# A change to a kernel

A Trainium2 kernel in raw Bass. Each change is traced through the code before it is run; then its result is given, and at the end why.

## The inputs

From the reference program:

~~~python
D_MODEL = 1024
BATCH = 1
SEQ = 512
DEPTH = 1
DEC_BATCH = 1
DEC_SEQ = 1024
PAST_LEN = 128
D_MIX = D_MODEL
A_WIDTH = D_MIX // 2
B_WIDTH = D_MIX - A_WIDTH
CHUNK = 128
A_HEADS = 4
A_HEAD_DIM = A_WIDTH // A_HEADS
POOL_WINDOWS = (2, 4, 8, 16)
B_GROUPS = len(POOL_WINDOWS)
B_GROUP_DIM = B_WIDTH // B_GROUPS
N_GROUPS = 4
EXPERTS_PER_GROUP = 8
N_EXPERTS = N_GROUPS * EXPERTS_PER_GROUP
TOP_K = 2
D_EXPERT = D_MODEL // 2
ROW_BLOCK = 128
N_MOD = 6
LN_EPS = 1e-5
ALPHA = (2.0 * DEPTH) ** 0.25
BETA = (8.0 * DEPTH) ** -0.25
kernel_name = "hybrid_sgu_pool_hmoe_encoder"
_drawn_inputs = setup_inputs
def setup_inputs(seed: int = 0) -> dict:
    key = jax.random.key(seed)
    ks = jax.random.split(key, 26)
    L = DEPTH
    def nrm(k, shape, s):
        return jax.random.normal(k, shape, jnp.float32) * s
    return {
        "x_prompt": nrm(ks[0], (BATCH, SEQ, D_MODEL), 1.0),
        "x_sample": nrm(ks[1], (DEC_BATCH, DEC_SEQ, D_MODEL), 1.0),
        "c_prompt": nrm(ks[2], (BATCH, D_MODEL), 1.0),
        "c_sample": nrm(ks[3], (DEC_BATCH, D_MODEL), 1.0),
        "w_ada": nrm(ks[4], (L, D_MODEL, N_MOD * D_MODEL), D_MODEL ** -0.5),
        "b_ada": nrm(ks[5], (L, N_MOD * D_MODEL), 0.02),
        "w_in": nrm(ks[6], (L, D_MODEL, 2 * A_WIDTH + B_WIDTH), D_MODEL ** -0.5),
        "v_norm_g": 1.0 + nrm(ks[7], (L, A_WIDTH), 0.02),
        "v_norm_b": nrm(ks[8], (L, A_WIDTH), 0.02),
        "w_spatial": nrm(ks[9], (L, A_HEADS, CHUNK, CHUNK), CHUNK ** -0.5),
        "b_spatial": 1.0 + nrm(ks[10], (L, A_HEADS, CHUNK), 0.1),
        "w_pool": nrm(ks[11], (L, B_GROUPS, B_GROUP_DIM, B_GROUP_DIM), B_GROUP_DIM ** -0.5),
        "pool_scale": 1.0 + nrm(ks[12], (L, B_WIDTH), 0.1),
        "w_out": nrm(ks[13], (L, D_MIX, D_MODEL), BETA * D_MIX ** -0.5),
        "ln1_g": 1.0 + nrm(ks[14], (L, D_MODEL), 0.02),
        "ln1_b": nrm(ks[15], (L, D_MODEL), 0.02),
        "w_route_group": nrm(ks[16], (L, D_MODEL, N_GROUPS), D_MODEL ** -0.5),
        "b_route_group": nrm(ks[17], (L, N_GROUPS), 0.01),
        "w_route_expert": nrm(ks[18], (L, D_MODEL, N_EXPERTS), D_MODEL ** -0.5),
        "b_route_expert": nrm(ks[19], (L, N_GROUPS, EXPERTS_PER_GROUP), 0.01),
        "w_gate_up": nrm(ks[20], (L, N_EXPERTS, D_MODEL, 2 * D_EXPERT), D_MODEL ** -0.5),
        "w_down": nrm(ks[21], (L, N_EXPERTS, D_EXPERT, D_MODEL), BETA * D_EXPERT ** -0.5),
        "ln2_g": 1.0 + nrm(ks[22], (L, D_MODEL), 0.02),
        "ln2_b": nrm(ks[23], (L, D_MODEL), 0.02),
    }
def setup_inputs(seed=0):
    import zlib
    import numpy as np
    out = dict(_drawn_inputs(seed))
    spreads = {}
    factors = {'v_norm_g': 5.944,
     'v_norm_b': 8.0,
     'b_route_group': 20.694,
     'b_route_expert': 13.566,
     'ln2_g': 7.961,
     'ln2_b': 8.214,
     'b_spatial': 3.036,
     'pool_scale': 2.76}
    for name, (base, spread) in spreads.items():
        noise = np.random.default_rng([zlib.crc32(name.encode()), seed]).standard_normal(out[name].shape)
        drawn = base * np.exp(spread * noise) if base else spread * noise
        out[name] = __import__('jax').numpy.asarray(drawn.astype(out[name].dtype))
    for name, factor in factors.items():
        out[name] = (out[name] * factor).astype(out[name].dtype)
    return out
~~~

## The kernel

This version passes the check below. Parts that the changes do not touch are left out, as marked.

~~~python
from contextlib import ExitStack
import concourse.bass as bass
from concourse import mybir
F32 = mybir.dt.float32
F32R = mybir.dt.float32r
I32 = mybir.dt.int32
ACT = mybir.ActivationFunctionType
ALU = mybir.AluOpType
AX = mybir.AxisListType
P = 128
D = 1024
KD = D // P
SEQS = (512, 1024)
T = sum(SEQS)
NT = T // P
SEQ_TILES = ((0, SEQS[0] // P), (SEQS[0] // P, NT))
AW = D // 2
HEADS = 4
WINDOWS = (2, 4, 8, 16)
NG = 4
EPG = 8
NE = NG * EPG
DE = D // 2
KE = DE // P
NMOD = 6
EPS = 1e-5
ALPHA = 2.0 ** 0.25
PAIRS = 2 * T
MAXBLK = (PAIRS + NE * P) // P
# ... lines 30 to 40 stand in the diff
    def done(self, ins):
        ins.then_inc(self.sem, 1)
        self.n += 1
    def sync(self):
        self.eng.wait_ge(self.sem, self.base + self.n)
# ... lines 46 to 48 left out
    def enter(self, i, per):
        self.start = self.base + self.n
        self.per = per
        self.base, self.n = self.start + i * per, 0
    def leave(self, count):
        assert self.n == self.per, (self.n, self.per)
        self.base, self.n = self.start + count * self.per, 0
def encoder(nc, ins, outs):
    ctx = ExitStack()
    with ctx:
        names = []
        def sem(name):
            names.append(name)
            return ctx.enter_context(nc.semaphore(name))
        base = (nc.sbuf_base + 63) // 64 * 64
        top = nc.sbuf_usable_end
        class Region:
            def __init__(self, start):
                self.at = start
            def take(self, name, shape, dt=F32):
                n = 4
                for s in shape[1:]:
                    n *= s
                t = nc.alloc_sbuf_tensor_at(name, list(shape), dt, offset=self.at)
                self.at += (n + 31) // 32 * 32
                assert self.at <= top, (name, self.at - top)
                return t
# ... lines 76 to 80 left out
        win_h = r.take("win_h", [P, KD, 3 * AW], F32R)
        win_l = r.take("win_l", [P, KD, 3 * AW], F32R)
        r = Region(W0)
# ... lines 84 to 86 left out
        r = Region(W0)
        gu_raw = r.take("gu_raw", [P, GU_SLOTS, 2, D])
        gu_h = r.take("gu_h", [P, GU_SLOTS, 2, D], F32R)
        dn_raw = r.take("dn_raw", [P, DN_SLOTS, 2, D])
        assert r.at <= C0
# ... lines 92 to 99 stand in the diff
        x1 = r.take("x1", [P, NT, D])
        r = Region(C0)
        router_w = r.take("router_w", [P, KD, NG + NE])
        router_b = r.take("router_b", [P, NG + NE])
        C1 = r.at
        TOP0 = top // 32 * 32 - 3744
        r = Region(TOP0)
        logits = r.take("logits", [P, NT, NG + NE])
# ... lines 108 to 111 left out
        KEPT0 = r.at
        ident = r.take("ident", [P, P])
        half_neg = r.take("half_neg", [P, 1])
        r = Region(C1)
# ... lines 116 to 118 left out
        w_spT = r.take("w_spT", [P, HEADS, P])
        b_sp = r.take("b_sp", [P, HEADS])
        w_pool = r.take("w_pool", [P, len(WINDOWS), P])
        pool_s = r.take("pool_s", [P, len(WINDOWS)])
# ... lines 123 to 133 stand in the diff
        p_sb = [r.take(f"p_sb{s}", [P, AW]) for s in range(2)]
        p_old = r.take("p_old", [P, AW])
        pooledT = r.take("pooledT", [P, len(WINDOWS), P])
        v_stat = r.take("v_stat", [P, 6])
# ... lines 138 to 149 stand in the diff
        xr = r.take("xr", [P, D])
        res = r.take("res", [P, D])
# ... lines 152 to 177 left out
        both = r.take("both", [P, NT, NE])
# ... lines 179 to 184 left out
        before = r.take("before", [P, NT + 1, NE])
# ... lines 186 to 226 left out
        ps = [ctx.enter_context(nc.psum_tensor(f"bank{b}", [P, 512], F32)) for b in range(8)]
        mod_d = nc.dram_tensor("mod_rows", (2, NMOD * D), F32).ap()
# ... lines 229 to 231 left out
        x_in = (ins["x_prompt"][0], ins["x_sample"][0])
        y_out = (outs[0][0], outs[1][0])
        def x_rows(q, t):
            return x_in[q][bass.ds((t - SEQ_TILES[q][0]) * P, P), :]
        def bcast(row, n):
            return row.to_broadcast([P, n])
        w_ada = ins["w_ada"][0].rearrange("(k p) n -> p k n", p=P)
        w_in = ins["w_in"][0].rearrange("(k p) n -> p k n", p=P)
        w_out = ins["w_out"][0].rearrange("(k p) n -> p k n", p=P)
# ... lines 241 to 247 stand in the diff
            " v_normed u_made u_gelu p_made p_kept p_copied s_made a_ready aT_made aT_copied pooled"
            " pooled_copied b_made b_copied"
# ... lines 250 to 256 left out
            " y_idx y_scattered"
            " last_loaded y_loaded_0 y_loaded_1 x1_loaded_0 x1_loaded_1 y_summed f_taken f_var f_rstd f_shift f_gained f_ready"
# ... lines 259 to 265 stand in the diff
        gu_loaded = [sem(f"gu_loaded{c}") for c in range(4)]
        dn_loaded = [sem(f"dn_loaded{c}") for c in range(2)]
        def gu_slot(buf, e, c):
            n = (4 * e + c) % GU_SLOTS
            return buf[:, n, :, :] if isinstance(n, int) else buf[:, bass.ds(n, 1), :, :].rearrange("p a k n -> p (a k) n")
# ... lines 271 to 322 stand in the diff
                elif k == 0:
                    sp.wait_ge(S["p_made"], NT)
# ... lines 325 to 327 left out
            def load_mod2(q):
                for dst, m in ((g1b, 2), (sc2b, 4), (sh2b, 3)):
                    sp.dma_start(dst[:], bcast(mod_d[q:q + 1, m * D:(m + 1) * D], D)).then_inc(S["mod2_loaded"], 16)
            sp.dma_start(ln_g[:], bcast(ins["ln1_g"], D)).then_inc(S["mod2_loaded"], 16)
            sp.dma_start(ln_b[:], bcast(ins["ln1_b"], D)).then_inc(S["mod2_loaded"], 16)
            load_mod2(0)
            def second(t, q, first=False):
                if not first:
                    sp.wait_ge(S["res_ready"], t)
                sp.dma_start(xr[:], x_rows(q, t)).then_inc(S["xr_loaded"], 16)
# ... lines 338 to 353 left out
            def load_gu(e, c):
# ... lines 355 to 358 left out
                src = w_gu[e, :, 2 * c:2 * c + 2, :] if isinstance(e, int) else w_gu[bass.ds(e, 1), :, 2 * c:2 * c + 2, :].rearrange("a p k n -> p (a k) n")
                sp.dma_start(gu_slot(gu_raw, e, c), src).then_inc(gu_loaded[c], 16)
            def load_dn(e, c):
# ... lines 362 to 365 left out
                src = w_dn[e, :, 2 * c:2 * c + 2, :] if isinstance(e, int) else w_dn[bass.ds(e, 1), :, 2 * c:2 * c + 2, :].rearrange("a p k n -> p (a k) n")
                sp.dma_start(dn_slot(dn_raw, e, c), src).then_inc(dn_loaded[c], 16)
# ... lines 368 to 399 left out
            for dst, src in ((g2b[0], mod_d[0:1, 5 * D:6 * D]), (g2b[1], mod_d[1:2, 5 * D:6 * D]),
                             (ln2_g, ins["ln2_g"]), (ln2_b, ins["ln2_b"])):
                sp.dma_start(dst[:], bcast(src, D)).then_inc(S["last_loaded"], 16)
# ... lines 403 to 419 left out
        def _(pool):
# ... lines 421 to 423 left out
            nc.gpsimd.affine_select(out=ident[:], in_=ident[:], compare_op=ALU.not_equal, fill=1.0, base=0,
                                    pattern=[[-1, P]], channel_multiplier=1).then_inc(S["ident_made"], 1)
# ... lines 426 to 429 left out
            for g, w in enumerate(WINDOWS):
                h = w // 2
                for b, shift in [(bands[:, v, g, :], 0) for v in range(3)] + [(band_prev[:, g, :], -P), (band_next[:, g, :], P)]:
                    st.done(nc.gpsimd.affine_select(out=b, in_=b, compare_op=ALU.is_ge, fill=0.0, base=shift + h,
                                                    pattern=[[-1, P]], channel_multiplier=1))
# ... lines 435 to 468 stand in the diff
                pool.wait_ge(S["x1_ready"], t + 1)
# ... lines 470 to 472 left out
                st.done(nc.gpsimd.tensor_tensor(h2[:], x1[:, t, :] if isinstance(t, int) else x1[:, bass.ds(t, 1), :].rearrange("p a n -> p (a n)"), sc2b[:], ALU.mult))
                st.sync()
                nc.gpsimd.tensor_tensor(h2[:], h2[:], sh2b[:], ALU.add).then_inc(S["h2_ready"], 1)
            def plus_one(n):
                pool.wait_ge(S["mod2_loaded"], 16 * n)
                st.done(nc.gpsimd.tensor_scalar(sc2b[:], sc2b[:], 1.0, None, ALU.add))
# ... lines 479 to 544 left out
            def f_add(i, s):
# ... lines 546 to 548 left out
                nc.gpsimd.tensor_tensor(fin[s][:], r2[s][:], ln2_b[:], ALU.add).then_inc(S["f_ready"], 1)
# ... lines 550 to 555 left out
            with pool.Fori(1, NT // 2 - 1) as i:
# ... lines 557 to 559 left out
            for s in range(2):
                pool.wait_ge(S["f_gained"], NT - 1 + s)
                pool.wait_ge(S[f"f_stored_{s}"], 16 * (NT // 2 - 1))
                nc.gpsimd.tensor_tensor(fin[s][:], r2[s][:], ln2_b[:], ALU.add).then_inc(S["f_ready"], 1)
        @block.scalar
        def _(act):
            act.wait_ge(S["c_loaded"], 32)
# ... lines 567 to 584 stand in the diff
                    act.wait_ge(S["s_made"], t)
                nc.scalar.activation(v_sb[:], ps[2][:], ACT.Gelu_apprx_tanh).then_inc(S["v_gelu"], 1)
                if nxt:
                    high_x(t + 1, 1 - s)
                act.wait_ge(S["u_made"], t + 1)
                if not (isinstance(t, int) and t == 0):
                    act.wait_ge(S["a_ready"], t)
                nc.scalar.activation(u_sb[:], ps[3][:], ACT.Gelu_apprx_tanh).then_inc(S["u_gelu"], 1)
                if prev:
                    copy_aT(t - 1)
                act.wait_ge(S["p_made"], t + 1)
                if not (isinstance(t, int) and t < 2):
                    act.wait_ge(S["p_kept"], t - 1)
                nc.scalar.activation(p_sb[s][:], ps[4][:], ACT.Copy).then_inc(S["p_copied"], 1)
            def copy_aT(t):
                act.wait_ge(S["aT_made"], t + 1)
                dst = z2T[:, t, 0:4, :] if isinstance(t, int) else z2T[:, bass.ds(t, 1), 0:4, :].rearrange("p a k m -> p (a k) m")
                nc.scalar.activation(dst, ps[6][:].rearrange("p (k m) -> p k m", k=4), ACT.Copy).then_inc(S["aT_copied"], 1)
            high_x(0, 0)
            z_tile(0, 0, True, False)
            z_tile(1, 1, True, True)
            with act.Fori(1, NT // 2 - 1) as i:
                for s in range(2):
                    z_tile(2 * i + s, s, True, True)
            z_tile(NT - 2, 0, True, True)
            z_tile(NT - 1, 1, False, True)
            copy_aT(NT - 1)
# ... lines 612 to 617 stand in the diff
                    act.wait_ge(S["mix_made"], t - 1)
                src = z2T[:, t, :, :] if isinstance(t, int) else z2T[:, bass.ds(t, 1), :, :].rearrange("p a k m -> p (a k) m")
                nc.scalar.activation(z2_h[s][:], src, ACT.Copy).then_inc(S["z2_h_made"], 1)
            def normalise(t):
                act.wait_ge(S["shift_ready"], t + 1)
                nc.scalar.activation(res[:], res[:], ACT.Identity, scale=rstd[:, 0:1], bias=nmr[:, 0:1]).then_inc(S["res_normed"], 1)
# ... lines 624 to 650 left out
            def high_gu(e, c):
                act.wait_ge(gu_loaded[c], 16 * (e + 1))
                nc.scalar.activation(gu_slot(gu_h, e, c), gu_slot(gu_raw, e, c), ACT.Copy).then_inc(S["gu_split_h"], 1)
            def high_dn(e, c):
                act.wait_ge(dn_loaded[c], 16 * (e + 1))
                nc.scalar.activation(dn_slot(dn_h, e, c), dn_slot(dn_raw, e, c), ACT.Copy).then_inc(S["dn_split_h"], 1)
# ... lines 657 to 661 left out
            def high_aT(i):
                act.wait_ge(S["aT_e_made"], i + 1)
                nc.scalar.activation(aT_h[:], ps[4][:].rearrange("p (k m) -> p k m", k=KE), ACT.Copy).then_inc(S["aT_h_made"], 1)
# ... lines 665 to 708 left out
            def f_norm(t, s):
                act.wait_ge(S["f_shift"], t + 1)
                nc.scalar.activation(r2[s][:], r2[s][:], ACT.Identity, scale=rstd2[s][:, 0:1], bias=nmr2[s][:, 0:1]).then_inc(S["f_scaled"], 1)
            def store_y(t, s, q):
                act.wait_ge(S["f_ready"], t + 1)
                nc.scalar.dma_start(y_out[q][bass.ds((t - SEQ_TILES[q][0]) * P, P), :], fin[s][:]).then_inc(S[f"f_stored_{s}"], 16)
            f_norm(0, 0)
            f_norm(1, 1)
            for q, (lo, hi) in enumerate(SEQ_TILES):
                last = hi if hi < NT else NT - 2
                with act.Fori(lo // 2, last // 2) as i:
# ... lines 720 to 726 left out
        @block.vector
# ... lines 728 to 733 stand in the diff
                st.done(nv.tensor_scalar(bands[:, 0, g, :], band_prev[:, 0, :], float(h), float(w), ALU.add, ALU.min))
                st.done(nv.tensor_scalar(bands[:, 2, g, :], band_prev[:, 0, :], -1.0, float(P + h), ALU.mult, ALU.add))
# ... lines 736 to 743 left out
            for g, w in enumerate(WINDOWS):
# ... lines 745 to 747 left out
            dve.wait_ge(S["ident_made"], 1)
# ... lines 749 to 770 stand in the diff
                nv.tensor_tensor(dst, ps[6][:].rearrange("p (k m) -> p k m", k=4),
                                 pool_s[:, :, None].to_broadcast([P, 4, P]), ALU.mult).then_inc(S["b_copied"], 1)
            def pooled_copy(t):
                dve.wait_ge(S["pooled"], t + 1)
# ... lines 775 to 781 stand in the diff
                dve.wait_ge(S["v_gelu"], t + 1)
                st.done(nv.bn_stats(v_stat[:], v_sb[:]))
                st.sync_apart()
# ... lines 785 to 790 stand in the diff
                st.done(nv.tensor_tensor(v_sb[:], v_sb[:], vg[:], ALU.mult))
                st.sync()
                nv.tensor_tensor(v_sb[:], v_sb[:], vb[:], ALU.add).then_inc(S["v_normed"], 1)
                if nxt:
# ... lines 795 to 800 stand in the diff
                    dve.wait_ge(S["aT_made"], t)
                for h in range(HEADS):
                    c = slice(h * P, (h + 1) * P)
                    last = nv.scalar_tensor_tensor(a_sb[:, c], ps[5][:, c], b_sp[:, h:h + 1], u_sb[:, c], ALU.add, ALU.mult)
                last.then_inc(S["a_ready"], 1)
# ... lines 806 to 818 stand in the diff
            pooled_copy(NT - 1)
            b_out(NT - 1)
            for k in range(KD):
                dve.wait_ge(S["wout_h_made"], k + 1)
                nv.tensor_tensor(wout_l[:, k, :], wout_raw[k % 4][:], wout_h[:, k, :].bitcast(F32), ALU.subtract).then_inc(S["wout_l_made"], 1)
            def low_z(t, s):
                dve.wait_ge(S["z2_h_made"], t + 1)
                src = z2T[:, t, :, :] if isinstance(t, int) else z2T[:, bass.ds(t, 1), :, :].rearrange("p a k m -> p (a k) m")
                nv.tensor_tensor(z2_l[s][:], src, z2_h[s][:].bitcast(F32), ALU.subtract).then_inc(S["z2_l_made"], 1)
            def second(t, s):
# ... lines 829 to 836 left out
                nv.scalar_tensor_tensor(res[:], xr[:], ALPHA, res[:], ALU.mult, ALU.add).then_inc(S["res_ready"], 1)
# ... lines 838 to 843 left out
                nv.tensor_scalar(mv[:, 1:2], mv[:, 1:2], EPS, None, ALU.add).then_inc(S["var_ready"], 1)
                dve.wait_ge(S["rstd_ready"], t + 1)
                nv.scalar_tensor_tensor(nmr[:], mv[:, 0:1], -1.0, rstd[:], ALU.mult, ALU.mult).then_inc(S["shift_ready"], 1)
            def x1_out(t):
# ... lines 848 to 850 left out
                dst = x1[:, t, :] if isinstance(t, int) else x1[:, bass.ds(t, 1), :].rearrange("p a n -> p (a n)")
                nv.tensor_tensor(dst, res[:], ln_b[:], ALU.add).then_inc(S["x1_ready"], 1)
            def logits_out(t):
                dve.wait_ge(S["logit_made"], t + 1)
                dst = logits[:, t, :] if isinstance(t, int) else logits[:, bass.ds(t, 1), :].rearrange("p a n -> p (a n)")
                nv.tensor_tensor(dst, ps[6][:, 0:NG + NE], router_b[:], ALU.add).then_inc(S["logit_read"], 1)
# ... lines 857 to 871 left out
            with dve.Fori(2, NT // 2 - 1) as i:
                st.enter(i - 2, 2 * 6)
                for s in range(2):
                    norm_tile(2 * i + s, s)
            st.leave(NT // 2 - 3)
            norm_tile(NT - 2, 0, nxt=False)
            norm_tile(NT - 1, 1, nxt=False)
            logits_out(NT - 2)
# ... lines 880 to 888 stand in the diff
                step(nv.tensor_reduce(em[:], tmp, AX.X, ALU.max))
                step(nv.tensor_tensor(dst, tmp, em[:, :, None].to_broadcast([P, NT, n]), ALU.is_equal))
            step(nv.tensor_reduce(gmax[:], G, AX.X, ALU.max))
            nv.tensor_tensor(g_a[:], G, gmax[:, :, None].to_broadcast([P, NT, NG]), ALU.subtract).then_inc(S["g_shifted"], 1)
            first_max(g_b[:], g_b[:], gmax, G, NG)
            step(nv.tensor_scalar(g_b[:], g_b[:], -1.0, FAR, ALU.add, ALU.mult))
            step(nv.tensor_tensor(e2[:].rearrange("p t (g e) -> p t g e", g=NG), E.rearrange("p t (g e) -> p t g e", g=NG),
                                  g_b[:, :, :, None].to_broadcast([P, NT, NG, EPG]), ALU.add))
            step(nv.tensor_reduce(v1[:], e2[:], AX.X, ALU.max))
            first_max(oh[0][:], e_t[:], v1, e2[:], NE)
            step(nv.scalar_tensor_tensor(e2[:], oh[0][:], -2 * FAR, e2[:], ALU.mult, ALU.add))
            step(nv.tensor_reduce(v2[:], e2[:], AX.X, ALU.max))
            first_max(oh[1][:], e_t[:], v2, e2[:], NE)
            nv.tensor_tensor(both[:], oh[0][:], oh[1][:], ALU.add).then_inc(S["sel_ready"], 1)
            nv.tensor_tensor(v2[:], v2[:], v1[:], ALU.subtract).then_inc(S["top_diff"], 1)
# ... lines 904 to 969 left out
            def low_gu(e, c):
                dve.wait_ge(S["gu_split_h"], 4 * e + c + 1)
                nv.tensor_tensor(gu_slot(gu_l, e, c), gu_slot(gu_raw, e, c), gu_slot(gu_h, e, c).bitcast(F32), ALU.subtract).then_inc(S["gu_split_l"], 1)
            def low_dn(e, c):
                dve.wait_ge(S["dn_split_h"], 2 * e + c + 1)
                nv.tensor_tensor(dn_slot(dn_l, e, c), dn_slot(dn_raw, e, c), dn_slot(dn_h, e, c).bitcast(F32), ALU.subtract).then_inc(S["dn_split_l"], 1)
            def gate(i):
# ... lines 977 to 979 left out
                nv.tensor_tensor(act_a[:], ps[1][:], act_s[:], ALU.mult).then_inc(S["act_ready"], 1)
            def low_aT(i):
                dve.wait_ge(S["aT_h_made"], i + 1)
                nv.tensor_tensor(aT_l[:], ps[4][:].rearrange("p (k m) -> p k m", k=KE), aT_h[:].bitcast(F32), ALU.subtract).then_inc(S["aT_l_made"], 1)
# ... lines 984 to 1015 left out
            def f_sum(i, s, q):
# ... lines 1017 to 1025 left out
                nv.scalar_tensor_tensor(r2[s][:], x1t[s][:], ALPHA, r2[s][:], ALU.mult, ALU.add).then_inc(S["f_taken"], 1)
# ... lines 1027 to 1032 left out
                nv.tensor_scalar(mv2[s][:, 1:2], mv2[s][:, 1:2], EPS, None, ALU.add).then_inc(S["f_var"], 1)
            def f_gain(t, s):
                dve.wait_ge(S["f_scaled"], t + 1)
                nv.tensor_tensor(r2[s][:], r2[s][:], ln2_g[:], ALU.mult).then_inc(S["f_gained"], 1)
            def f_offset(t, s):
                dve.wait_ge(S["f_rstd"], t + 1)
                nv.scalar_tensor_tensor(nmr2[s][:], mv2[s][:, 0:1], -1.0, rstd2[s][:], ALU.mult, ALU.mult).then_inc(S["f_shift"], 1)
# ... lines 1040 to 1044 left out
            for q, (lo, hi) in enumerate(((1, SEQ_TILES[0][1] // 2), (SEQ_TILES[1][0] // 2, NT // 2))):
# ... lines 1046 to 1051 left out
                st.leave(hi - lo)
            f_gain(NT - 1, 1)
        @block.tensor
        def _(pe):
            mm = nc.tensor.matmul
            def three(out, lh, ll, rh, rl, start, stop):
                mm(out, lh, rh, start=start, stop=False)
                mm(out, lh, rl, start=False, stop=False)
                return mm(out, ll, rh, start=False, stop=stop)
# ... lines 1061 to 1087 stand in the diff
            def z_part(out, s, part):
                c = slice(part * AW, (part + 1) * AW)
                for k in range(KD):
                    last = three(out, hT_h[s][:, k, :], hT_l[s][:, k, :], win_h[:, k, c], win_l[:, k, c], k == 0, k == KD - 1)
                return last
            def w_pool_mm(t):
# ... lines 1094 to 1096 left out
                for g in range(4):
                    last = mm(ps[6][:, g * P:(g + 1) * P], w_pool[:, g, :], pooledT[:, g, :], start=True, stop=True)
# ... lines 1099 to 1106 left out
            def pool_mm(t, s, kind, prev, nxt, prev_src=p_old):
# ... lines 1108 to 1115 left out
                for g in range(4):
                    c = slice(g * P, (g + 1) * P)
                    last = mm(ps[7][:, c], p_sb[s][:, c], bands[:, kind, g, :], start=True, stop=not (prev or nxt))
                    if prev:
                        last = mm(ps[7][:, c], prev_src[:, c], band_prev[:, g, :], start=False, stop=not nxt)
                    if nxt:
                        last = mm(ps[7][:, c], p_sb[1 - s][:, c], band_next[:, g, :], start=False, stop=True)
                last.then_inc(S["pooled"], 1)
            def z_tile(t, s, nxt, b2, prev, edge=(1, True, True)):
                pe.wait_ge(S["hT_l_made"], t + 1)
                if not (isinstance(t, int) and t == 0):
                    pe.wait_ge(S["v_gelu"], t)
                z_part(ps[2][:], s, 1).then_inc(S["v_made"], 1)
                if nxt:
# ... lines 1130 to 1140 stand in the diff
                pe.wait_ge(S["v_normed"], t + 1)
                if not (isinstance(t, int) and t == 0):
                    pe.wait_ge(S["a_ready"], t)
# ... lines 1144 to 1154 stand in the diff
            z_tile(0, 0, True, False, False)
            z_tile(1, 1, True, False, True, first_t)
            z_tile(2, 0, True, True, True)
            z_tile(3, 1, True, True, True)
            z_tile(4, 0, True, True, True, last_t)
            z_tile(5, 1, True, True, True, first_t)
            with pe.Fori(3, NT // 2 - 1) as i:
                for s in range(2):
                    z_tile(2 * i + s, s, True, True, True)
            z_tile(NT - 2, 0, True, True, True)
# ... lines 1165 to 1217 left out
            mm(ps[1][:, 0:NT * NE], ones[:], sel, start=True, stop=True).then_inc(S["ranks_made"], 1)
# ... lines 1219 to 1235 left out
            def gate_up(i, e):
# ... lines 1237 to 1239 left out
                for c in range(4):
                    pe.wait_ge(S["gu_split_l"], 4 * e + c + 1)
                    w_h, w_l = gu_slot(gu_h, e, c), gu_slot(gu_l, e, c)
                    for b in range(2):
                        n = slice(512 * b, 512 * (b + 1))
                        for k in range(2):
                            kk = 2 * c + k
# ... lines 1247 to 1255 left out
            def down(i, e):
                pe.wait_ge(S["aT_l_made"], i + 1)
                pe.wait_ge(S["y_ready"], i + 1)
                for c in range(2):
                    pe.wait_ge(S["dn_split_l"], 2 * e + c + 1)
                    w_h, w_l = dn_slot(dn_h, e, c), dn_slot(dn_l, e, c)
                    for b in range(2):
                        n = slice(512 * b, 512 * (b + 1))
                        for k in range(2):
                            kk = 2 * c + k
# ... lines 1266 to 1304 left out
def kernel(**inputs):
# ... lines 1306 to 1309 left out
    arrays, ins = {}, {}
    for name in INPUTS:
        a = np.ascontiguousarray(inputs[name])
        arrays[f"in_{name}"] = a
        ins[name] = nc.dram_tensor(f"in_{name}", a.shape, mybir.dt.from_np(a.dtype), kind="ExternalInput").ap()
# ... lines 1315 to 1318 left out
~~~

## The check

Each version is built for the chip and then run in the instruction-level simulator with its race detector on. The run must end, and the outputs must be finite and agree with the reference within bounds. A version can fail by a data race, a semaphore race, a deadlock, NaN or inf, wrong values, a read of memory that it has not written, or a refusal by the build. The simulator fills memory that was never written with NaN and refuses most reads of bytes that still belong to an earlier tile.

## Change 1, to the kernel above

~~~diff
--- before.py
+++ after.py
@@ -30,11 +30,16 @@
 TAB = MAXBLK + 2
 NO_ROW = 4096.0
 FAR = 1e30
-ADA_N = 512
-CH = 4
 GU_SLOTS = 7
 DN_SLOTS = 4
+ADA_N = 256
 N_ADA = NMOD * D // ADA_N
+N_ADA1 = 2 * D // ADA_N
+ADA_PER_TILE = 3
+ADA_TILES = -(-(N_ADA - N_ADA1) // ADA_PER_TILE)
+CB = NMOD * KD
+ADA_SLOTS = 6
+WIN_SLOTS = 4
 class Steps:
     def __init__(self, eng, sem, carrier):
         self.eng, self.sem, self.carrier, self.base, self.n = eng, sem, carrier, 0, 0
@@ -92,8 +97,7 @@
         gu_l = Region(W0).take("gu_l", [P, GU_SLOTS, 2, D], F32R)
         dn_l = Region(W0 + 2 * GU_SLOTS * 2 * D * 4).take("dn_l", [P, DN_SLOTS, 2, D], F32R)
         r = Region(Z0)
-        ada = [r.take(f"ada{s}", [P, CH, ADA_N]) for s in range(3)]
-        b_ada_sb = r.take("b_ada_sb", [2, NMOD * D])
+        ada = [r.take(f"ada{s}", [P, KD, ADA_N]) for s in range(ADA_SLOTS)]
         r = Region(Z0)
         z2T = r.take("z2T", [P, NT, KD, P])
         r = Region(Z0)
@@ -123,11 +127,21 @@
         vg = r.take("vg", [P, AW])
         vb = r.take("vb", [P, AW])
         B0 = r.at
-        sc1 = r.take("sc1", [P, D])
-        sh1 = r.take("sh1", [P, D])
+        c_in = r.take("c_in", [2 * KD, P])
+        c_act = r.take("c_act", [2 * KD, P])
+        cT = r.take("cT", [P, 2 * KD])
+        bias_rows = r.take("bias_rows", [CB, P])
+        bias = r.take("bias", [P, CB])
+        mod = r.take("mod", [P, 2, CB])
+        gain1 = r.take("gain1", [P, 2, KD])
+        mod_rows = r.take("mod_rows", [2 * CB, P])
         xs = r.take("xs", [P, D])
-        hT_h = [r.take(f"hT_h{s}", [P, KD, P], F32R) for s in range(2)]
-        hT_l = [r.take(f"hT_l{s}", [P, KD, P], F32R) for s in range(2)]
+        hT = r.take("hT", [P, KD, P])
+        hT_h = [r.take("hT_h0", [P, KD, P], F32R)]
+        hT_l = [r.take("hT_l0", [P, KD, P], F32R)]
+        B1 = r.at
+        hT_h.append(r.take("hT_h1", [P, KD, P], F32R))
+        hT_l.append(r.take("hT_l1", [P, KD, P], F32R))
         u_sb = r.take("u_sb", [P, AW])
         v_sb = r.take("v_sb", [P, AW])
         a_sb = r.take("a_sb", [P, AW])
@@ -138,12 +152,9 @@
         v_mv = r.take("v_mv", [P, 2])
         v_rstd = r.take("v_rstd", [P, 1])
         assert r.at <= KEPT0
-        r = Region(B0)
-        mod = r.take("mod", [2, NMOD * D])
-        win_raw = [r.take(f"win_raw{s}", [P, 3 * AW]) for s in range(2)]
-        c_in = r.take("c_in", [2 * KD, P])
-        c_act = r.take("c_act", [2 * KD, P])
-        cT = r.take("cT", [P, 2 * KD])
+        r = Region(B1)
+        win_raw = [r.take(f"win_raw{s}", [P, 3 * AW]) for s in range(WIN_SLOTS)]
+        assert r.at <= KEPT0
         r = Region(C1)
         z2_h = [r.take(f"z2_h{s}", [P, KD, P], F32R) for s in range(2)]
         z2_l = [r.take(f"z2_l{s}", [P, KD, P], F32R) for s in range(2)]
@@ -241,7 +252,7 @@
         w_gu = ins["w_gate_up"][0].rearrange("e (k p) n -> e p k n", p=P)
         w_dn = ins["w_down"][0].rearrange("e (k p) n -> e p k n", p=P)
         S = {n: sem(n) for n in (
-            "c_loaded small_loaded ada_bias c_silu cT_made cT_copied ident_made ident_zero"
+            "c_loaded small_loaded ada_bias c_silu cT_made biasT_made cT_copied mod_made modT_made ident_made ident_zero"
             " consts_made mod_row mod_stored wsp_loaded wspT_made wspT_copied band_edge"
             " band_made bands_ready win_h_made win_l_made"
             " mod1_loaded x_loaded h_ready xT_made hT_h_made hT_l_made v_made v_gelu v_stats v_rs"
@@ -259,7 +270,7 @@
             " f_stored_0 f_stored_1"
             " f_scaled dve_steps pool_steps dve_carrier pool_carrier sp_carrier"
         ).split()}
-        ada_loaded = [sem(f"ada_loaded{s}") for s in range(3)]
+        ada_loaded = [sem(f"ada_loaded{s}") for s in range(ADA_SLOTS)]
         ada_used = sem("ada_used")
         win_loaded = [sem(f"win_loaded{k}") for k in range(KD)]
         wout_loaded = [sem(f"wout_loaded{k}") for k in range(KD)]
@@ -271,52 +282,65 @@
         def dn_slot(buf, e, c):
             n = (2 * e + c) % DN_SLOTS
             return buf[:, n, :, :] if isinstance(n, int) else buf[:, bass.ds(n, 1), :, :].rearrange("p a k n -> p (a k) n")
+        def ada_slot(n):
+            if n < N_ADA1:
+                return n % ADA_SLOTS, n // ADA_SLOTS + 1
+            half = ADA_SLOTS // 2
+            m = n - N_ADA1
+            had = len([i for i in range(N_ADA1) if i % ADA_SLOTS == half + m % half])
+            return half + m % half, had + m // half + 1
+        def last_in_slot(n):
+            before = [i for i in range(n) if ada_slot(i)[0] == ada_slot(n)[0]]
+            return before[-1] if before else None
+        def ada_of(t):
+            lo = N_ADA1 + ADA_PER_TILE * t
+            return range(min(lo, N_ADA), min(lo + ADA_PER_TILE, N_ADA))
         block = ctx.enter_context(nc.Block())
         @block.sync
         def _(sp):
             sp.dma_start(c_in[0:KD, :], ins["c_prompt"].rearrange("a (k p) -> (a k) p", p=P)).then_inc(S["c_loaded"], 16)
             sp.dma_start(c_in[KD:2 * KD, :], ins["c_sample"].rearrange("a (k p) -> (a k) p", p=P)).then_inc(S["c_loaded"], 16)
-            sp.dma_start(b_ada_sb[:], ins["b_ada"].to_broadcast([2, NMOD * D])).then_inc(S["ada_bias"], 16)
-            n = 0
-            for j in range(N_ADA):
-                for kk in range(KD // CH):
-                    if n >= 3:
-                        sp.wait_ge(ada_used, n - 2)
-                    sp.dma_start(ada[n % 3][:], w_ada[:, kk * CH:(kk + 1) * CH, j * ADA_N:(j + 1) * ADA_N]).then_inc(ada_loaded[n % 3], 16)
-                    n += 1
-                if j == 0:
-                    for dst, src in ((vg[:], bcast(ins["v_norm_g"], AW)), (vb[:], bcast(ins["v_norm_b"], AW)),
-                                     (w_pool[:], ins["w_pool"][0].rearrange("g c d -> c g d")),
-                                     (router_w[:, :, 0:NG], ins["w_route_group"][0].rearrange("(k p) n -> p k n", p=P)),
-                                     (router_w[:, :, NG:NG + NE], ins["w_route_expert"][0].rearrange("(k p) n -> p k n", p=P)),
-                                     (router_b[:, 0:NG], bcast(ins["b_route_group"], NG)),
-                                     (router_b[:, NG:NG + NE], bcast(ins["b_route_expert"].rearrange("a g e -> a (g e)"), NE))):
-                        sp.dma_start(dst, src).then_inc(S["small_loaded"], 16)
-                    with nc.allow_non_contiguous_dma(reason="1024 words in all"):
-                        sp.dma_start(b_sp[:], ins["b_spatial"][0].rearrange("h q -> q h")).then_inc(S["small_loaded"], 16)
-                        sp.dma_start(pool_s[:], ins["pool_scale"][0].rearrange("(g c) -> c g", c=P)).then_inc(S["small_loaded"], 16)
-                    sp.dma_start(w_spT[:], ins["w_spatial"][0].rearrange("h q p -> q h p")).then_inc(S["wsp_loaded"], 16)
+            sp.dma_start(bias_rows[:], ins["b_ada"].rearrange("a (c p) -> (a c) p", p=P)).then_inc(S["ada_bias"], 16)
+            def load_ada(n):
+                slot, before = ada_slot(n)[0], last_in_slot(n)
+                if before is not None:
+                    sp.wait_ge(ada_used, before + 1)
+                sp.dma_start(ada[slot][:], w_ada[:, :, n * ADA_N:(n + 1) * ADA_N]).then_inc(ada_loaded[slot], 16)
+            def load_x(t, q):
+                if not (isinstance(t, int) and t == 0):
+                    sp.wait_ge(S["xT_made"], t)
+                sp.dma_start(xs[:], x_rows(q, t)).then_inc(S["x_loaded"], 16)
+            load_ada(0)
+            sp.dma_start(w_spT[:], ins["w_spatial"][0].rearrange("h q p -> q h p")).then_inc(S["wsp_loaded"], 16)
+            for n in range(1, N_ADA1):
+                load_ada(n)
+            load_x(0, 0)
             for k in range(KD):
-                if k >= 2:
-                    sp.wait_ge(S["win_l_made"], k - 1)
-                sp.dma_start(win_raw[k % 2][:], w_in[:, k, :]).then_inc(win_loaded[k], 16)
-            sp.wait_ge(S["mod_row"], N_ADA)
-            sp.dma_start(mod_d, mod[:]).then_inc(S["mod_stored"], 16)
+                if k >= WIN_SLOTS:
+                    sp.wait_ge(S["win_l_made"], k - WIN_SLOTS + 1)
+                sp.dma_start(win_raw[k % WIN_SLOTS][:], w_in[:, k, :]).then_inc(win_loaded[k], 16)
+            for dst, src in ((vg[:], bcast(ins["v_norm_g"], AW)), (vb[:], bcast(ins["v_norm_b"], AW)),
+                             (w_pool[:], ins["w_pool"][0].rearrange("g c d -> c g d")),
+                             (router_w[:, :, 0:NG], ins["w_route_group"][0].rearrange("(k p) n -> p k n", p=P)),
+                             (router_w[:, :, NG:NG + NE], ins["w_route_expert"][0].rearrange("(k p) n -> p k n", p=P)),
+                             (router_b[:, 0:NG], bcast(ins["b_route_group"], NG)),
+                             (router_b[:, NG:NG + NE], bcast(ins["b_route_expert"].rearrange("a g e -> a (g e)"), NE))):
+                sp.dma_start(dst, src).then_inc(S["small_loaded"], 16)
+            with nc.allow_non_contiguous_dma(reason="1024 words in all"):
+                sp.dma_start(b_sp[:], ins["b_spatial"][0].rearrange("h q -> q h")).then_inc(S["small_loaded"], 16)
+                sp.dma_start(pool_s[:], ins["pool_scale"][0].rearrange("(g c) -> c g", c=P)).then_inc(S["small_loaded"], 16)
+            for n in ada_of(0):
+                load_ada(n)
+            load_x(1, 0)
+            for t in range(ADA_TILES):
+                load_x(t + 2, 0 if t + 2 < SEQ_TILES[0][1] else 1)
+                for n in ada_of(t + 1):
+                    load_ada(n)
+            sp.wait_ge(S["mod_row"], 1)
+            sp.dma_start(mod_d.rearrange("s (c j) -> (s c) j", j=P), mod_rows[:]).then_inc(S["mod_stored"], 16)
+            with sp.Fori(ADA_TILES + 2, NT) as t:
+                load_x(t, 1)
             sp.wait_ge(S["mod_stored"], 16)
-            def load_mod1(q):
-                sp.dma_start(sc1[:], bcast(mod_d[q:q + 1, D:2 * D], D)).then_inc(S["mod1_loaded"], 16)
-                sp.dma_start(sh1[:], bcast(mod_d[q:q + 1, 0:D], D)).then_inc(S["mod1_loaded"], 16)
-            def load_x(t, q):
-                sp.wait_ge(S["xT_made"], t)
-                sp.dma_start(xs[:], x_rows(q, t)).then_inc(S["x_loaded"], 16)
-            load_mod1(0)
-            sp.dma_start(xs[:], x_rows(0, 0)).then_inc(S["x_loaded"], 16)
-            for t in range(1, 4):
-                load_x(t, 0)
-            sp.wait_ge(S["h_ready"], 4)
-            load_mod1(1)
-            with sp.Fori(4, NT) as t:
-                load_x(t, 1)
             for k in range(KD):
                 if k >= 4:
                     sp.wait_ge(S["wout_l_made"], k - 3)
@@ -435,34 +459,9 @@
                     st.sync()
                     nc.gpsimd.affine_select(out=b, in_=b, compare_op=ALU.is_gt, fill=0.0, base=h - shift,
                                             pattern=[[1, P]], channel_multiplier=-1).then_inc(S["band_made"], 1)
-            def modulate(t):
-                if isinstance(t, int) and t == 0:
-                    pool.wait_ge(S["mod1_loaded"], 32)
-                    st.done(nc.gpsimd.tensor_scalar(sc1[:], sc1[:], 1.0, None, ALU.add))
-                    st.sync()
-                if isinstance(t, int) and t == 4:
-                    pool.wait_ge(S["mod1_loaded"], 64)
-                    st.done(nc.gpsimd.tensor_scalar(sc1[:], sc1[:], 1.0, None, ALU.add))
-                    st.sync()
-                pool.wait_ge(S["x_loaded"], 16 * (t + 1))
-                st.done(nc.gpsimd.tensor_tensor(xs[:], xs[:], sc1[:], ALU.mult))
-                st.sync()
-                nc.gpsimd.tensor_tensor(xs[:], xs[:], sh1[:], ALU.add).then_inc(S["h_ready"], 1)
-            def v_power(t):
+            with pool.Fori(0, NT) as t:
                 pool.wait_ge(S["v_stats"], t + 1)
                 nc.gpsimd.tensor_tensor(v_rstd[:], v_mv[:, 1:2], half_neg[:], ALU.pow).then_inc(S["v_rs"], 1)
-            modulate(0)
-            modulate(1)
-            for t in (0, 1, 2):
-                v_power(t)
-                modulate(t + 2)
-            with pool.Fori(3, NT - 2) as t:
-                st.enter(t - 3, 1)
-                v_power(t)
-                modulate(t + 2)
-            st.leave(NT - 5)
-            v_power(NT - 2)
-            v_power(NT - 1)
             def second(t):
                 pool.wait_ge(S["var_ready"], t + 1)
                 nc.gpsimd.tensor_tensor(rstd[:], mv[:, 1:2], half_neg[:], ALU.pow).then_inc(S["rstd_ready"], 1)
@@ -567,18 +566,18 @@
             nc.scalar.activation(c_act[:], c_in[:], ACT.Silu).then_inc(S["c_silu"], 1)
             act.wait_ge(S["cT_made"], 1)
             nc.scalar.activation(cT[:], ps[0][:, 0:2 * KD], ACT.Copy).then_inc(S["cT_copied"], 1)
+            act.wait_ge(S["biasT_made"], 1)
+            nc.scalar.activation(bias[:], ps[3][:, 0:CB], ACT.Copy).then_inc(S["cT_copied"], 1)
             act.wait_ge(S["wspT_made"], 1)
             nc.scalar.activation(w_spT[:], ps[1][:].rearrange("p (h q) -> p h q", h=HEADS), ACT.Copy).then_inc(S["wspT_copied"], 1)
             for k in range(KD):
                 act.wait_ge(win_loaded[k], 16)
-                nc.scalar.activation(win_h[:, k, :], win_raw[k % 2][:], ACT.Copy).then_inc(S["win_h_made"], 1)
+                nc.scalar.activation(win_h[:, k, :], win_raw[k % WIN_SLOTS][:], ACT.Copy).then_inc(S["win_h_made"], 1)
             def high_x(t, s):
-                act.wait_ge(S["xT_made"], t + 1)
+                act.wait_ge(S["h_ready"], t + 1)
                 if not (isinstance(t, int) and t < 2):
                     act.wait_ge(S["p_made"], t - 1)
-                for b in range(2):
-                    last = nc.scalar.activation(hT_h[s][:, 4 * b:4 * b + 4, :], ps[b][:].rearrange("p (k m) -> p k m", k=4), ACT.Copy)
-                last.then_inc(S["hT_h_made"], 1)
+                nc.scalar.activation(hT_h[s][:], hT[:], ACT.Copy).then_inc(S["hT_h_made"], 1)
             def z_tile(t, s, nxt, prev):
                 act.wait_ge(S["v_made"], t + 1)
                 if not (isinstance(t, int) and t == 0):
@@ -612,6 +611,7 @@
             for k in range(KD):
                 act.wait_ge(wout_loaded[k], 16)
                 nc.scalar.activation(wout_h[:, k, :], wout_raw[k % 4][:], ACT.Copy).then_inc(S["wout_h_made"], 1)
+            act.wait_ge(S["mod_stored"], 16)
             act.wait_ge(S["b_copied"], NT)
             def high_z(t, s):
                 if not (isinstance(t, int) and t < 2):
@@ -728,6 +728,9 @@
         def _(dve):
             st = Steps(dve, S["dve_steps"], S["dve_carrier"])
             nv = nc.vector
+            def step(ins):
+                st.done(ins)
+                st.sync()
             dve.wait_ge(S["consts_made"], 1)
             for g, w in enumerate(WINDOWS):
                 h = w // 2
@@ -749,22 +752,29 @@
             last = nv.tensor_tensor(bands[:].rearrange("p v g m -> p (v g) m"), bands[:].rearrange("p v g m -> p (v g) m"),
                                     ident[:, None, :].to_broadcast([P, 12, P]), ALU.subtract)
             last.then_inc(S["bands_ready"], 1)
-            dve.wait_ge(S["ada_bias"], 16)
-            for j in range(N_ADA):
-                dve.wait_ge(ada_used, (j + 1) * KD // CH)
-                c = slice(j * ADA_N, (j + 1) * ADA_N)
-                nv.tensor_tensor(mod[:, c], ps[2 + j % 2][0:2, :], b_ada_sb[:, c], ALU.add).then_inc(S["mod_row"], 1)
+            def mod_out(bank, columns, n):
+                lo = 2 * n - columns
+                dve.wait_ge(ada_used, n)
+                nv.tensor_tensor(mod[:, :, lo:2 * n], ps[bank][:, 0:2 * columns].rearrange("p (c s) -> p s c", s=2),
+                                 bias[:, None, lo:2 * n].to_broadcast([P, 2, columns]), ALU.add).then_inc(S["mod_made"], 1)
+            dve.wait_ge(S["cT_copied"], 2)
+            mod_out(2, 2 * N_ADA1, N_ADA1)
+            dve.wait_ge(S["mod_made"], 1)
+            step(nv.tensor_scalar(gain1[:], mod[:, :, KD:2 * KD], 1.0, None, ALU.add))
+            def low_x(t, s):
+                dve.wait_ge(S["hT_h_made"], t + 1)
+                nv.tensor_tensor(hT_l[s][:], hT[:], hT_h[s][:].bitcast(F32), ALU.subtract).then_inc(S["hT_l_made"], 1)
+            def modulate(t, q):
+                dve.wait_ge(S["xT_made"], t + 1)
+                for k in range(KD):
+                    last = nv.tensor_scalar(hT[:, k, :], ps[k // 4][:, (k % 4) * P:(k % 4 + 1) * P],
+                                            gain1[:, q, k:k + 1], mod[:, q, k:k + 1], ALU.mult, ALU.add)
+                last.then_inc(S["h_ready"], 1)
+            modulate(0, 0)
             for k in range(KD):
                 dve.wait_ge(S["win_h_made"], k + 1)
-                nv.tensor_tensor(win_l[:, k, :], win_raw[k % 2][:], win_h[:, k, :].bitcast(F32), ALU.subtract).then_inc(S["win_l_made"], 1)
+                nv.tensor_tensor(win_l[:, k, :], win_raw[k % WIN_SLOTS][:], win_h[:, k, :].bitcast(F32), ALU.subtract).then_inc(S["win_l_made"], 1)
             dve.wait_ge(S["small_loaded"], 16 * 9)
-            dve.wait_ge(S["mod_stored"], 16)
-            def low_x(t, s):
-                dve.wait_ge(S["hT_h_made"], t + 1)
-                for b in range(2):
-                    last = nv.tensor_tensor(hT_l[s][:, 4 * b:4 * b + 4, :], ps[b][:].rearrange("p (k m) -> p k m", k=4),
-                                            hT_h[s][:, 4 * b:4 * b + 4, :].bitcast(F32), ALU.subtract)
-                last.then_inc(S["hT_l_made"], 1)
             def b_out(t):
                 dve.wait_ge(S["b_made"], t + 1)
                 dst = z2T[:, t, 4:8, :] if isinstance(t, int) else z2T[:, bass.ds(t, 1), 4:8, :].rearrange("p a k m -> p (a k) m")
@@ -775,7 +785,7 @@
                 if not (isinstance(t, int) and t == 0):
                     dve.wait_ge(S["b_made"], t)
                 nv.tensor_copy(pooledT[:], ps[7][:].rearrange("p (g m) -> p g m", g=4)).then_inc(S["pooled_copied"], 1)
-            def z_tile(t, s, nxt, b2, pl):
+            def z_tile(t, s, nxt, b2, pl, q=1):
                 if not (isinstance(t, int) and t < 2):
                     dve.wait_ge(S["pooled"], t - 1)
                     nv.tensor_copy(p_old[:], p_sb[s][:]).then_inc(S["p_kept"], 1)
@@ -785,6 +795,8 @@
                 st.done(nv.bn_aggr(v_mv[:], v_stat[:]))
                 st.sync()
                 nv.tensor_scalar(v_mv[:, 1:2], v_mv[:, 1:2], EPS, None, ALU.add).then_inc(S["v_stats"], 1)
+                if nxt:
+                    modulate(t + 1, q)
                 dve.wait_ge(S["v_rs"], t + 1)
                 st.done(nv.tensor_scalar(v_sb[:], v_sb[:], v_mv[:, 0:1], v_rstd[:, 0:1], ALU.subtract, ALU.mult))
                 st.sync()
@@ -795,6 +807,12 @@
                     low_x(t + 1, 1 - s)
                 if b2:
                     b_out(t - 2)
+                if isinstance(t, int) and t < ADA_TILES:
+                    chunks = ada_of(t)
+                    mod_out(7, 2 * len(chunks), chunks[-1] + 1)
+                    if t == ADA_TILES - 1:
+                        dve.wait_ge(S["modT_made"], 1)
+                        nv.tensor_copy(mod_rows[:], ps[7][0:2 * CB, 0:P]).then_inc(S["mod_row"], 1)
                 dve.wait_ge(S["s_made"], t + 1)
                 dve.wait_ge(S["u_gelu"], t + 1)
                 if not (isinstance(t, int) and t == 0):
@@ -806,13 +824,13 @@
                 if pl:
                     pooled_copy(t - 1)
             low_x(0, 0)
-            z_tile(0, 0, True, False, False)
-            z_tile(1, 1, True, False, True)
-            with dve.Fori(1, NT // 2 - 1) as i:
-                st.enter(i - 1, 8)
+            for t in range(ADA_TILES):
+                z_tile(t, t % 2, True, t >= 2, t >= 1, 0 if t + 1 < SEQ_TILES[0][1] else 1)
+            with dve.Fori(ADA_TILES // 2, NT // 2 - 1) as i:
+                st.enter(i - ADA_TILES // 2, 8)
                 for s in range(2):
                     z_tile(2 * i + s, s, True, True, True)
-            st.leave(NT // 2 - 2)
+            st.leave(NT // 2 - 1 - ADA_TILES // 2)
             z_tile(NT - 2, 0, True, True, True)
             z_tile(NT - 1, 1, False, True, True)
             b_out(NT - 2)
@@ -880,9 +898,6 @@
             logits_out(NT - 1)
             dve.wait_ge(S["rt_consts"], 6)
             G, E = logits[:, :, 0:NG], logits[:, :, NG:NG + NE]
-            def step(ins):
-                st.done(ins)
-                st.sync()
             def first_max(dst, tmp, mx, src, n):
                 step(nv.tensor_tensor(tmp, src, mx[:, :, None].to_broadcast([P, NT, n]), ALU.is_ge))
                 step(nv.tensor_tensor(tmp, tmp, rev[:, None, 0:n].to_broadcast([P, NT, n]), ALU.mult))
@@ -1061,27 +1076,27 @@
             pe.wait_ge(S["ident_made"], 1)
             pe.wait_ge(S["c_silu"], 1)
             nc.tensor.transpose(ps[0][:, 0:2 * KD], c_act[:], ident[0:2 * KD, 0:2 * KD]).then_inc(S["cT_made"], 1)
+            pe.wait_ge(S["ada_bias"], 16)
+            nc.tensor.transpose(ps[3][:, 0:CB], bias_rows[:], ident[0:CB, 0:CB]).then_inc(S["biasT_made"], 1)
             pe.wait_ge(S["wsp_loaded"], 16)
             for h in range(HEADS):
                 last = nc.tensor.transpose(ps[1][:, h * P:(h + 1) * P], w_spT[:, h, :], ident[:])
             last.then_inc(S["wspT_made"], 1)
             pe.wait_ge(S["cT_copied"], 1)
             c_cols = cT[:].rearrange("p (s k) -> p k s", s=2)
-            n = 0
-            for j in range(N_ADA):
-                if j >= 2:
-                    pe.wait_ge(S["mod_row"], j - 1)
-                out = ps[2 + j % 2][0:2, :]
-                for kk in range(KD // CH):
-                    pe.wait_ge(ada_loaded[n % 3], 16 * (n // 3 + 1))
-                    for k in range(kk * CH, (kk + 1) * CH):
-                        last = mm(out, c_cols[:, k, :], ada[n % 3][:, k % CH, :], start=k == 0, stop=k == KD - 1)
-                    last.then_inc(ada_used, 1)
-                    n += 1
+            def ada_mm(out, n):
+                slot, count = ada_slot(n)
+                pe.wait_ge(ada_loaded[slot], 16 * count)
+                for c in range(ADA_N // P):
+                    for k in range(KD):
+                        last = mm(out[:, 2 * c:2 * c + 2], ada[slot][:, k, c * P:(c + 1) * P], c_cols[:, k, :], start=k == 0, stop=k == KD - 1)
+                last.then_inc(ada_used, 1)
+            for n in range(N_ADA1):
+                ada_mm(ps[2][:, 4 * n:4 * n + 4], n)
             def transposes(t):
-                pe.wait_ge(S["h_ready"], t + 1)
-                if not (isinstance(t, int) and t == 0):
-                    pe.wait_ge(S["hT_l_made"], t)
+                pe.wait_ge(S["x_loaded"], 16 * (t + 1))
+                if not (isinstance(t, int) and t == 0):
+                    pe.wait_ge(S["h_ready"], t)
                 for k in range(KD):
                     last = nc.tensor.transpose(ps[k // 4][:, (k % 4) * P:(k % 4 + 1) * P], xs[:, k * P:(k + 1) * P], ident[:])
                 last.then_inc(S["xT_made"], 1)
@@ -1130,11 +1145,19 @@
                     transposes(t + 1)
                 if b2:
                     w_pool_mm(t - 2)
+                taken = isinstance(t, int) and t < ADA_TILES
+                if taken:
+                    pe.wait_ge(S["mod_made"], t + 1)
+                    for j, n in enumerate(ada_of(t)):
+                        ada_mm(ps[7][:, 4 * j:4 * j + 4], n)
                 if not (isinstance(t, int) and t == 0):
                     pe.wait_ge(S["u_gelu"], t)
                 z_part(ps[3][:], s, 0).then_inc(S["u_made"], 1)
                 if prev:
                     a_transposes(t - 1)
+                if taken and t == ADA_TILES - 1:
+                    pe.wait_ge(S["mod_made"], t + 2)
+                    nc.tensor.transpose(ps[7][0:2 * CB, 0:P], mod[:].rearrange("p s c -> p (s c)"), ident[:]).then_inc(S["modT_made"], 1)
                 if not (isinstance(t, int) and t == 0):
                     pe.wait_ge(S["p_copied"], t)
                 z_part(ps[4][:], s, 2).then_inc(S["p_made"], 1)
@@ -1144,11 +1167,17 @@
                 for h in range(HEADS):
                     last = mm(ps[5][:, h * P:(h + 1) * P], w_spT[:, h, :], v_sb[:, h * P:(h + 1) * P], start=True, stop=True)
                 last.then_inc(S["s_made"], 1)
+                if taken:
+                    pe.wait_ge(S["mod_made"], t + 2)
+                    if t == ADA_TILES - 1:
+                        pe.wait_ge(S["mod_row"], 1)
                 if prev:
                     pool_mm(t - 1, 1 - s, *edge)
             pe.wait_ge(S["wspT_copied"], 1)
+            pe.wait_ge(S["cT_copied"], 2)
+            pe.wait_ge(S["mod_made"], 1)
+            transposes(0)
             pe.wait_ge(S["bands_ready"], 1)
-            transposes(0)
             pe.wait_ge(S["win_l_made"], KD)
             pe.wait_ge(S["small_loaded"], 16 * 9)
             first_t, last_t = (0, False, True), (2, True, False)
~~~

### Trace

1. Hunks in order.
- Constants: `ADA_N=256`, `N_ADA=24`, `N_ADA1=8`, `ADA_TILES=6`, `CB=48`, six ada slots, four win slots.
- Z0: six `ada` tiles [P,8,256], aliasing `z2T`.
- B0: `c_in`, `cT`, `bias`, `mod` [P,2,48], `gain1`, `mod_rows` [96,128], `hT`; `win_raw` moves to B1, aliasing `hT_h1`, `hT_l1`, `u_sb` onward.
- Semaphores `biasT_made`, `mod_made`, `modT_made`, six `ada_loaded`; slot helpers.
- SP: new load order, `mod_d` stored from `mod_rows`.
- Pool: `modulate` removed.
- ACT: bias copy from ps[3], `high_x` reads `hT`, wait on `mod_stored`.
- DVE: `mod_out`, `modulate`, `low_x`; six tiles unrolled.
- PE: bias transpose, `ada_mm` into ps[2] and ps[7], mod transpose into ps[7].

2. Space. B1 region, bytes: `hT_h1`+`hT_l1` 8192, `u_sb`,`v_sb`,`a_sb` 6144, `p_sb` 4096, `p_old` 2048, `pooledT` 2048, stats 96, total 22624. `win_raw` takes 4×6144=24576. Before B1 the new list takes 512+512+64+512+192+384+64+512+4096×4=19136, so the peak is B0+43712. The old second region took 24576+12288+1088=37952, the old main one B0+43104. Growth is 608 bytes; KEPT0−B0 cannot be formed from printed lines. `ada` is 6×8192=49152, equal to `z2T`.

3. ada slots against `z2T`. A slot is 8192 bytes, a `z2T` tile 4096, so slot j covers tiles 2j and 2j+1. Chunks 0..7 use slots 0-5,0,1; chunks 8..23 use 3,4,5 in turn, that is tiles 6..11. Is tile 6 written before the last ada read? The last read is chunk 23 in PE `z_tile(5)`. `copy_aT(6)` waits `aT_made>=7`, made in PE `z_tile(7)`; `b_out(6)` waits `b_made>=7`. Both come after those matmuls. Tiles 0..5 lie on slots 0-2, last read by chunks 6, 7, 2 before any z work. Counts: chunk 8 gives slot 3, had=1, count 2; chunk 11 count 3; chunk 23 (m=15) slot 3, count 7. Loads into slot 3 are chunks 3,8,11,14,17,20,23: seven. One DMA per semaphore is in flight, since each reload waits `ada_used>=before+1`.

4. SP order and deadlock. Sequence: ada 0..7, x0, win, smalls, ada 8-10, x1, x2, ada 11-13, x3, ... `load_x(2)` waits `xT_made>=2`, from `transposes(1)` in PE `z_tile(0)`, which needs x1 only. Ada 11 waits `ada_used>=9`, met in PE `z_tile(0)`. PE `z_tile(1)` needs x2 and chunks 11-13, all issued after those waits. At t=5 SP loads x7 (waits `xT_made>=7`, PE tile 5), then waits `mod_row>=1`, produced in DVE tile 5, then loads x8. PE tile 5 needs x6 and chunk 23, issued earlier. `win` loads k>=4 wait `win_l_made`, which DVE gives after `modulate(0,0)`; that needs `xT_made>=1`, and x0 is issued before win. PE `transposes(0)` waits `mod_made>=1`, from DVE after the bands work. No cycle.

5. ps[7] reuse. PE tile t: `w_pool_mm(t-2)`, then `ada_mm` into ps[7]. The previous reader is `pooled_copy(t-2)` of `pool_mm(t-2)`, issued at the end of PE tile t-1. For t>=2 `w_pool_mm(t-2)` consumes `pooledT` from that copy; its waits at lines 1094-1096 are not printed. For t=0,1 no pool matmul precedes, and `mod_made>=t+1` orders the earlier `mod_out` read. Before `pool_mm(t-1)` PE waits `mod_made>=t+2`, and `mod_row` at t=5. The transpose at t=5 waits `mod_made>=7`, which is 1+6 increments. DVE reaches `mod_out` after `v_normed` and before waiting `s_made`; it waits `ada_used>=11` at t=0, met before `u_made`. Consistent.

6. Accumulation groups. Groups in one bank run one after another; a new start clears bits only, and the Trainium skill (PSUM — Partial Sum Buffer) states data stays readable. Layout: column 4n+2c+s is (global chunk 2n+c, sequence s), matching `"p (c s) -> p s c"`. `mod_out(2,16,8)`: lo=0, columns 0:16. t=0: `mod_out(7,6,11)` gives 16:22; t=5: `mod_out(7,2,24)` gives 46:48. Shift is columns 0:8 and scale 8:16, as old `sh1`, `sc1`. `mod_rows` row s×48+c matches `(s c) j`. All 48 columns are written before the transpose.

7. ps[2], ps[3] first use. `z_part(ps[2])` follows `mod_made>=1`; ps[3] follows `cT_copied>=2`. `transposes(0)` into ps[0] follows `cT_copied`, into ps[1] `wspT_copied`. ACT reading ps[0] while PE writes ps[3], ps[1] touches different banks.

8. `hT` and ps[0:2]. `modulate(t+1)` overwrites `hT`; readers are `high_x(t)` and `low_x(t)`. `low_x(t)` waited `hT_h_made>=t+1` on DVE, so the ACT read is done. The DVE read in `low_x(t)` against the DVE write: `xT_made>=t+2` comes from `transposes(t+1)` in PE tile t, after `hT_l_made>=t+1`. Closed by that chain. `transposes(t)` waits `h_ready>=t` before overwriting ps[0], ps[1]. `low_x` reads `hT` through `hT_h_made`, which followed `h_ready`. `gain1` is covered by `step`; its read of `mod` waits `mod_made>=1`. q: `modulate(t+1,q)` gives 0 for tiles 1..3, else 1, and `load_x` agrees.

9. `win_raw` aliasing. `high_x(0,0)` writes `hT_h0`, below B1. `high_x(1,1)` writes `hT_h1` after `v_made>=1`, and PE waited `win_l_made>=8`. `low_x(1,1)`, `v_sb`, `u_sb` also follow `v_made`. `low_x(0,0)` writes `hT_l0`, outside the region.

10. Step count. DVE `z_tile` has stats, aggr, normalise, gain: 4 `done`, 8 per trip. `enter(i-3,8)` and `leave(2)` match i=3,4. The pool loop has no steps. `mod_out` writes disjoint columns of `mod` while `modulate` reads 0:8.

11. Removed `dve.wait_ge(S["mod_stored"],16)`. It guarded the old aliasing of `mod`. Now `mod_rows` lies in the C1 region reused in phase two. ACT waits `mod_stored` before `high_z`; `z2_l` follows `z2_h_made`; SP waits it before wout and mod2 loads. `wout_raw`, `wout_h` placement and other C1 tenants are in lines left out. `x_loaded` has one DMA in flight, since each load waits `xT_made>=t`.

12. Semaphore waits. `cT_copied>=1` on PE can be met only by the first ACT copy, ScalarE's queue being FIFO; the wait for `biasT_made` sits between the two. Operands: `modulate` has one PSUM tensor and two fp32 pointer scalars in SBUF; `mod_out` has one PSUM input with `bias` broadcast. The transposes take [48,128] with `ident[0:48,0:48]`, and [128,96] giving 96 partitions. fp32 matmuls with N=2 strided moving columns are element aligned.

13. Weighing. No certain fault was found. The riskiest access is `ada_mm` into ps[7] between pool uses, closed after by `pe.wait_ge(S["mod_made"], t + 2)` and before by the `pooledT` dependency of `w_pool_mm`. Residual doubt is the 608-byte growth against KEPT0. The forecast is a pass.

Verdict before the run: it passes the check (chance of passing: 66 in 100).

### Result

The version passed the check.

## Why change 1 passed

A near version failed with a data race:

~~~text
PsumBankConflict: PSUM bank conflict (core 0): Activation READ(bank0) and the earlier PE WRITE(bank0) both use PSUM bank 0, partitions 0-31, and nothing orders them: the earlier instruction is PE instruction #2 and engine Activation is only synchronized with PE instructions through #1.
Prior Instruction I-3429 :  PE Matmult wait:S[ada_bias]>=16 out=[dt.float32@bank0_set+128:[[512, 128], [1, 48]]] in=[dt.float32@ident_77_set:[[128, 48], [1, 48]], dt.float32@bias_rows_91_set:[[128, 48], [1, 128]]] start_tensor_calc=True stop_tensor_calc=True is_transpose=True tile_size=(64, 128) tile_position=(0, 0)  update:S[biasT_made]++1
[cut]
~~~

From that version to this one:

~~~diff
--- before.py
+++ after.py
@@ -568,5 +568,5 @@
             nc.scalar.activation(cT[:], ps[0][:, 0:2 * KD], ACT.Copy).then_inc(S["cT_copied"], 1)
             act.wait_ge(S["biasT_made"], 1)
-            nc.scalar.activation(bias[:], ps[0][:, P:P + CB], ACT.Copy).then_inc(S["cT_copied"], 1)
+            nc.scalar.activation(bias[:], ps[3][:, 0:CB], ACT.Copy).then_inc(S["cT_copied"], 1)
             act.wait_ge(S["wspT_made"], 1)
             nc.scalar.activation(w_spT[:], ps[1][:].rearrange("p (h q) -> p h q", h=HEADS), ACT.Copy).then_inc(S["wspT_copied"], 1)
@@ -1078,5 +1078,5 @@
             nc.tensor.transpose(ps[0][:, 0:2 * KD], c_act[:], ident[0:2 * KD, 0:2 * KD]).then_inc(S["cT_made"], 1)
             pe.wait_ge(S["ada_bias"], 16)
-            nc.tensor.transpose(ps[0][:, P:P + CB], bias_rows[:], ident[0:CB, 0:CB]).then_inc(S["biasT_made"], 1)
+            nc.tensor.transpose(ps[3][:, 0:CB], bias_rows[:], ident[0:CB, 0:CB]).then_inc(S["biasT_made"], 1)
             pe.wait_ge(S["wsp_loaded"], 16)
             for h in range(HEADS):
@@ -1176,4 +1176,5 @@
             pe.wait_ge(S["wspT_copied"], 1)
             pe.wait_ge(S["cT_copied"], 2)
+            pe.wait_ge(S["mod_made"], 1)
             transposes(0)
             pe.wait_ge(S["bands_ready"], 1)
~~~

The version holds where the new bias transpose meets ScalarE's copy of `cT`. TensorE issues the `c_act` transpose into `ps[0]` (`cT_made`), and then the bias transpose, which waits only on `ada_bias`. ScalarE reads `ps[0][:, 0:2 * KD]` after `cT_made` alone, so nothing orders that read against the second transpose.

In the near version the bias transpose wrote `ps[0][:, P:P + CB]`. That is I-3429 in the message: `bank0_set+128`, 48 columns, updating `biasT_made`. The ScalarE instruction is not printed. It is likely the `cT` copy, which is synchronized only through PE instruction #1. Columns 0:16 and 128:176 are disjoint. The deciding rule is in the Trainium skill (PSUM — Partial Sum Buffer): two engines on one bank and quadrant collide even at different addresses. The message applies the same rule.

This version writes `ps[3][:, 0:CB]` and copies from there after `biasT_made`. Bank 3 is next written by `z_part(ps[3][:], s, 0)`, which stands behind `pe.wait_ge(S["cT_copied"], 2)`. The added `pe.wait_ge(S["mod_made"], 1)` orders VectorE's read of `ps[2]` in `mod_out` before the first `z_part(ps[2][:], s, 1)`; `pe.wait_ge(S["hT_l_made"], t + 1)` already carries that order, since VectorE waits `mod_made` before `low_x(0, 0)`, and a version without the added wait alone is not run. The pass is the simulator's and settles nothing about the chip.

The trace in hindsight. Step 7 decided it: ScalarE's read of `ps[0]` meets TensorE's writes to `ps[3]` and `ps[1]` in different banks, and the reuse of `ps[2]` and `ps[3]` is closed by `mod_made` and `cT_copied`. Step 13 ranked `ps[7]` riskiest; the near version broke at the bias bank.

Steps 2, 5 and 11 rested on left-out lines: the room below `KEPT0`, the waits of `w_pool_mm`, and the other tenants of `C1`. The result settles all three for this check: the 608 extra bytes fit, and no race was reported on `ps[7]` or `mod_rows`.

To carry over. When a change adds a transpose or matmul into PSUM, check which bank it writes and whether another engine may still be reading that bank under an earlier semaphore. Disjoint columns of one bank and quadrant do not separate the two accesses; a different bank or a wait does.
